# A change to a kernel

A Trainium2 kernel in raw Bass. Each change is traced through the code before it is run; then its result is given, and at the end why.

## The inputs

From the reference program:

~~~python
D_MODEL = 1024
BATCH = 1
SEQ = 512
DEPTH = 1
CHUNK = 64
HEAD_DIM = 64
N_HEADS_FOX = 8
N_HEADS_CHUNK = 8
WIDTH_FOX = N_HEADS_FOX * HEAD_DIM
WIDTH_CHUNK = N_HEADS_CHUNK * HEAD_DIM
LEFT_CHUNKS = 8
BAND_CHUNKS = LEFT_CHUNKS + 1
REL_CLIP = 128
Q_BLOCK = 128
D_FF = 2816
CONV_WIDTH = 3
LN_EPS = 1e-5
N_MOD = 6
PROJ_SIZES = (WIDTH_FOX, WIDTH_FOX, WIDTH_FOX, N_HEADS_FOX,
              WIDTH_CHUNK, WIDTH_CHUNK, WIDTH_CHUNK, D_MODEL, D_MODEL)
PROJ_COLS = sum(PROJ_SIZES)
DEPTH_2 = 2
N_MIXERS = 2
N_META = 16
N_HEADS = 16
QK_NOPE_DIM = 64
QK_ROPE_DIM = 32
QK_HEAD_DIM = QK_NOPE_DIM + QK_ROPE_DIM
V_HEAD_DIM = 64
Q_LORA_RANK = 384
KV_LORA_RANK = 256
ROPE_THETA = 10000.0
POOL_WINDOWS = (2, 4, 8, 16)
N_POOL_GROUPS = len(POOL_WINDOWS)
POOL_GROUP_DIM = D_MODEL // N_POOL_GROUPS
NORM_EPS = 1e-6
N_MLA_LAYERS = len(range(0, DEPTH_2, N_MIXERS))
N_POOL_LAYERS = DEPTH_2 - N_MLA_LAYERS
_drawn_inputs = setup_inputs
def setup_inputs(seed=0):
    out = dict(first_inputs(seed))
    for name, value in second_inputs(seed + 1).items():
        if name != "x":
            out[name + "_2"] = value
    return out
def setup_inputs(seed=0):
    import zlib
    import numpy as np
    out = dict(_drawn_inputs(seed))
    spreads = {}
    factors = {'rel_bias': 2.98, 'conv_b': 5.038, 'b_ada': 2.886, 'ffn_conv_b_2': 5.217}
    for name, (base, spread) in spreads.items():
        noise = np.random.default_rng([zlib.crc32(name.encode()), seed]).standard_normal(out[name].shape)
        drawn = base * np.exp(spread * noise) if base else spread * noise
        out[name] = __import__('jax').numpy.asarray(drawn.astype(out[name].dtype))
    for name, factor in factors.items():
        out[name] = (out[name] * factor).astype(out[name].dtype)
    return out
~~~

## The kernel

This version passes the check below. Parts that the changes do not touch are left out, as marked.

~~~python
from contextlib import ExitStack
import concourse.bass as bass
from concourse import mybir
P = 128
D = 1024
KD = D // P
S1 = 512
META = 16
S2 = S1 + META
H1 = 8
H2 = 16
FF = 2816
# ... lines 13 to 61 left out
def tiles_in(name, k, before=None):
    return sum(1 for n, _, p in BATCH[name][:before] for j in range(n) if (p + j) % 4 == k)
# ... lines 64 to 69 left out
def free_before(name, batch, i, g=0):
    k = (BATCH[name][batch][2] + i) % 4
    return g * tiles_in(name, k) + (FREE0[name][k] + tiles_in(name, k, batch) + i // 4)
# ... lines 73 to 102 left out
ADA_PE = (5, 6, 7)
ADA_DVE = KD - len(ADA_PE)
LAST_DVE = 5
def program(nc, xT, meta, stream, ada, vecs, consts, rel, rope, yT):
    with ExitStack() as ctx:
        def sb(name, cols, dt=F32):
            return ctx.enter_context(nc.sbuf_tensor(name, [P, cols], dt))
# ... lines 110 to 119 left out
        RS = sb("RS", S2)
# ... lines 121 to 129 left out
        cond = sb("cond", 8)
# ... lines 131 to 138 left out
        (ada1_w,) = region(("ada1_w", KD * D, F32))
        H_hi = sb("H_hi", KD * S2, F32R)
        H_lo = sb("H_lo", KD * S2, F32R)
        (_, QK, XC, ada_w, ada_acc) = region(
            ("shift", SHIFT, F32), ("QK", 16 * S1, F32), ("XC", KD * S2, F32), ("ada_w", KD * D, F32),
            ("ada_acc", D, F32))
# ... lines 145 to 166 left out
        z_all, band_w = region(("z_all", 5 * D, F32), ("band_w", 4 * P, F32))
# ... lines 168 to 179 left out
        def ada_rows_of(c, k):
            return (ada1_w if isinstance(c, int) and c == 1 else ada_w)[:, k * D:(k + 1) * D]
# ... lines 182 to 188 left out
        def ada_sum(c):
            return QK[:, 0:D] if isinstance(c, int) and c == 1 else ada_acc[:, :]
        ada_used, ada_pe, ada_mm, cond_ok = sem("ada_used"), sem("ada_pe"), sem("ada_mm"), sem("cond_ok")
# ... lines 192 to 286 left out
        def wait_y1(eng, name, s, k):
            if k < 4:
                wait_out(eng, name, 0, k, 0)
            elif s == 0:
# ... lines 291 to 299 left out
        def z_tile(i, m=None):
            return z_all[:, i * D:(i + 1) * D] if m is None else z_all[:, i * D + m * P:i * D + (m + 1) * P]
# ... lines 302 to 326 left out
        def wtile(t, slot, kk, m, cols=4):
            o = slot * BLK + (kk * cols + m) * P
# ... lines 329 to 335 left out
        def wait_tile(eng, name, bi, i, g=0):
# ... lines 337 to 343 left out
        def wait_out(eng, name, bi, i, g=0):
            eng.wait_ge(free[(BATCH[name][bi][2] + i) % 4], free_before(name, bi, i, g) + 2)
        def wait_half(eng, name, s, i):
# ... lines 347 to 349 left out
            elif name == "pool":
                eng.wait_ge(tail_ok[1], 6 + i + 1)
            elif m < 3:
# ... lines 353 to 363 left out
        class Chain:
            def __init__(self, eng, s):
                self.eng, self.s, self.base, self.k, self.g, self.per = eng, s, 0, 0, None, 0
            def done(self, ins):
                ins.then_inc(self.s, 1)
                self.k += 1
            def wait(self, back=0):
                n = self.base + self.k - back
                self.eng.wait_ge(self.s, n if self.g is None else self.g * self.per + n)
# ... lines 373 to 406 left out
        def o_psum2(par, late, sums=None):
            a, b = ((0, 256), (256, S2))[late]
            r = slice(0, P) if sums is None else slice(64 * (par ^ sums), 64 * (par ^ sums) + 64)
# ... lines 410 to 432 left out
        def rel_part1(t, p, par=None):
            o = (p % 2) * 512 + (par or 0) * 256
            return t[:, o:o + (512 if par is None else 256)]
# ... lines 436 to 449 left out
        def o_psum1(par=None):
            if par is not None:
# ... lines 452 to 457 left out
        def o_turned1(i=None):
            return PS[:, 3, S1:2 * S1] if i is None else PS[:, 3, S1 + i * QB:S1 + (i + 1) * QB]
# ... lines 460 to 464 left out
        def _(sp):
            for k in range(KD):
                sp.dma_start(X[:, k * S2 + META:(k + 1) * S2], xT[k]).then_inc(x_in[k], 16)
            def load_w(n, slot, at=None):
                if at is None:
# ... lines 470 to 473 left out
            def load_ada(n, slot):
                if isinstance(n, int) and n < KD:
                    pass
                elif isinstance(n, int) and n < 2 * KD:
                    sp.wait_ge(x_in[slot], 16)
                    sp.dma_start(ada1_w[:, slot * D:(slot + 1) * D],
                                 ada[ds(n, 1)].rearrange("a p c -> p (a c)")).then_inc(x_in[slot], 16)
                    return
                elif isinstance(n, int) and n < 3 * KD:
# ... lines 483 to 485 left out
                    else:
                        sp.wait_ge(ada_used, c * ADA_DVE + k + 1)
                else:
                    sp.wait_ge(ada_used, n + (2 * ADA_DVE - 3 * KD + 1))
                sp.dma_start(ada_w[:, slot * D:(slot + 1) * D],
# ... lines 491 to 530 left out
                    else:
                        sp.wait_ge(xh_ok[s], TAIL_N["down_c"] * KD + k + 1)
                    sp.dma_start(yT[k][:, a - META:b - META], X[:, k * S2 + a:k * S2 + b]).then_inc(out_done, 16)
            sp.wait_ge(out_done, 2 * 16 * KD)
        @block.tensor
        def _(pe):
            cnt_ = {"sq": 0, "norm": 0}
            pe.sem_inc(w_used, RING)
            pe.sem_inc(pt_full, 2)
            def spans(T, name=None):
                return [(0, S1, 0)] if T == S1 else [(*half(s, name), COL2) for s in range(2)]
            def mm3(out, w_h, w_l, x_h, x_l, cuts, start, stop):
                last = None
                for i, (w, x) in enumerate(((w_l, x_h), (w_h, x_l), (w_h, x_h))):
                    for a, b, c0 in cuts:
                        last = pe.matmul(out[:, c0 + a:c0 + b], w, x[:, a:b], start=start and i == 0,
                                         stop=stop and i == 2)
# ... lines 548 to 554 stand in the diff
                    kk = kks[bi_] if isinstance(kks, tuple) else kks
                    pe.wait_ge(w_lo_ok, n + (b + 1 + RING))
                    for m in range(tiles):
                        if bi_ == 0:
                            begin(name, bi, m, g)
                            if place is not None:
                                place(m)
                        for k in range(kk):
                            kt = done + k
                            if m == 0 and h_ready is not None:
                                pe.wait_ge(h_ready[0], h_ready[1] + kt + 1)
                            xh, xl = x(kt)
                            last = mm3(PS[:, (BATCH[name][bi][2] + m) % 4, :], wtile(w_hi, slot, k, m, cols),
                                       wtile(w_lo, slot, k, m, cols), xh, xl, spans(T, name), bi_ == 0 and k == 0,
                                       bi_ == len(blocks) - 1 and k == kk - 1)
                        if bi_ == len(blocks) - 1 and m < tiles - 1:
# ... lines 571 to 577 stand in the diff
                    for k in range(n):
                        pe.wait_ge(ready[k], 16)
                        x = src(k)
                        for a, b, c0 in spans(T):
                            last = pe.matmul(PS[:, 1, c0 + a:c0 + b], ones[:, :], x[:, a:b],
                                             start=k == 0, stop=k == n - 1)
                    last.then_inc(n_mean, 1)
                if cnt_["norm"] and square_of is None:
                    pe.wait_ge(n_rs, cnt_["norm"])
                cnt_["norm"] += 1
                for k in range(n):
                    cnt_["sq"] += 1
                    pe.wait_ge(n_sq, cnt_["sq"])
                    for a, b, c0 in spans(T):
                        square = square_of(k) if square_of is not None else ht(work, k % (4 if mean else 2), T)
                        last = pe.matmul(PS[:, bank, c0 + a:c0 + b], ones[:, :], square[:, a:b],
                                         start=k == 0, stop=k == n - 1)
# ... lines 595 to 674 left out
            def attention2():
# ... lines 676 to 731 left out
                for p in range(pairs):
                    for t in range(U):
# ... lines 734 to 736 left out
                        elif p + 1 < pairs:
# ... lines 738 to 740 left out
                        elif p + par:
# ... lines 742 to 753 left out
            def ada_turn(c):
                first = isinstance(c, int) and c < 2
                if first:
                    pe.wait_ge(cond_ok, 1)
                    for i, k in enumerate(ADA_PE):
                        wait_ada(pe, c, k)
                        ada_rows(c, ada_rows_of(c, k), cond[:, k:k + 1].to_broadcast([P, P]), i == 0, False)\
                            .then_inc(ada_pe, 1)
                    pe.wait_ge(ada_used, (c + 1) * ADA_DVE)
                else:
                    pe.wait_ge(ada_used, c * KD + (2 * ADA_DVE - KD))
                ada_rows(c, ada_sum(c), ones[:, :], not first, True).then_inc(ada_mm, 1)
            ada_turn(0)
            ada_turn(1)
            pe.wait_ge(vec_in, 16)
            pe.wait_ge(shift_ok, 2)
            pe.matmul(PS[:, 2, 512:512 + KD], ones[:, :], vec[:, VEC["ln1_b"]:VEC["ln1_b"] + KD], start=True, stop=True)\
              .then_inc(lnw_ok, 1)
# ... lines 772 to 778 stand in the diff
            pe.matmul(PS[:, 2, 512:512 + 2 * 64], ones[:, :], lnw[:, 0:2 * 64], start=True, stop=True).then_inc(lnw_ok, 1)
            with pe.Fori(0, 2) as g:
                for b in range(4):
                    slot = (BLK0["v"] + b) % RING
                    pe.wait_ge(w_lo_ok, g * 4 + (BLK0["v"] + b + 1 + RING))
                    for t in range(4):
                        if b == 0:
                            begin("v", 0, t, g)
                        for k in range(2):
                            kt = b * 2 + k
                            wr = slice(slot * BLK + k * 512, slot * BLK + k * 512 + 512)
                            hs = slice(kt * S2 + t * P, kt * S2 + t * P + P)
                            for j, (l, r) in enumerate(((H_lo, w_hi), (H_hi, w_lo), (H_hi, w_hi))):
                                last = pe.matmul(PS[:, t, 0:512], l[:, hs], r[:, wr],
                                                 start=kt == 0 and j == 0, stop=kt == 7 and j == 2)
                        if b == 3 and t < 3:
                            last.then_inc(full, 1)
# ... lines 796 to 804 left out
            with pe.Fori(0, 2) as g:
                n = g * 12 + BLK0["merge"]
                batch("merge", 0, g, n, range(0, 4), 4, 2, 4, hx(S1), S1)
                pe.wait_ge(o1_lo, FOX1)
                batch("merge", 1, g, n, range(4, 6), 4, 2, 4, ox("fox"), S1)
                batch("merge", 2, g, n, range(6, 10), 4, 2, 4, hx(S1), S1)
                pe.wait_ge(o1_lo, PAIRS1)
                batch("merge", 3, g, n, range(10, 12), 4, 2, 4, ox("chunk"), S1)
            def mgx(k):
                return mg_hi[:, k * S1:(k + 1) * S1], mg_lo[:, k * S1:(k + 1) * S1]
            batch("out", 0, 0, BLK0["out"], range(4), 4, 2, 4, mgx, S1, (ml_ok, 4))
# ... lines 816 to 819 left out
            def half_block(name, b, s, rows, k0, x, start, stop, begin_tile=None, told=0, teller=None, h_wait=None,
# ... lines 821 to 825 left out
                for m in range(4):
                    if begin_tile is not None:
                        begin_tile(m)
                    for k in range(rows):
                        if m == 0 and h_wait is not None:
                            h_wait(k0 + k)
                        xh, xl = x(k0 + k)
                        last = mm3(PS[:, m, :], wtile(w_h, slot, k, m), wtile(w_l, slot, k, m), xh, xl,
                                   [(*half(s, name), COL2)] if cuts is None else cuts, start and k == 0,
# ... lines 835 to 837 left out
                    if aside is not None:
                        aside(m)
                return last
            def last_pair(name, s, k0, x, h_wait, cuts=None):
# ... lines 842 to 848 left out
                for m in range(4):
                    for i in range(2):
                        for k in range(2):
# ... lines 852 to 855 left out
                            last = mm3(PS[:, m, :], wtile(h_w[i], at[i], k, m), wtile(l_w[i], at[i], k, m), xh, xl,
                                       [(*half(s, name), COL2)] if cuts is None else cuts, False, i == 1 and k == 1)
# ... lines 858 to 883 left out
            def spread(name, s, i):
                l = NORMS1[name]
                pe.wait_ge(dg1_ok, 2 * value1(l, s, i))
                pe.matmul(spread1(i, s), ones[:, :], diag1(i, s), start=True, stop=True).then_inc(row1_ok, 1)
            def spread_means(name, s):
                spread(name, s, 0)
                if name == "out":
                    spread(name, s, 1)
            def spread_last(name, s):
                if name == "out":
                    spread(name, s, 3)
                spread(name, s, 4)
            def tail1(name, x, rows, ready):
# ... lines 897 to 914 left out
                def beside(b, m):
                    if b == 0 and m < 2:
                        sums_y(name, 0, 4 * m, 4 * m + 4)
                    elif b == 0 and m == 3:
                        spread_means(name, 0)
                    elif b == 1 and m == 3:
                        sums_squares(name, 0, 0, 4)
                    elif b == 2 and m == 0:
                        sums_squares(name, 0, 4, KD)
                    elif b == 2 and m == 3:
                        spread(name, 0, 2)
                for s in range(2):
                    done = r0
                    for i in range(4):
                        b = nb - 4 + i
                        last = half_block(name, nb + b, s, rows[b], done, x, b == 0, i == 3,
                                          begin_tile=(lambda m: begin(name, 0, m, 1)) if b == 0 else None,
                                          told=(4 - s) * (i == 3), teller=tl1_ok, h_wait=ready, cuts=[CUTS1[s]],
                                          aside=(lambda m: beside(i, m)) if s else None)
                        if s:
                            last.then_inc(w_used, 1)
# ... lines 936 to 951 stand in the diff
                        if s:
                            begin(name, 0, m, 0)
                    def h_wait(k):
                        pe.wait_ge(hh1_ok, tile1(l, s, k))
                    for b in range(2 if s else 4):
                        last = half_block(name, b, s, 2, 2 * b, x, b == 0, b == 3,
                                          begin_tile=begin_tile if b == 0 else None,
                                          h_wait=h_wait, cuts=None if cuts is None else [cuts[s]],
                                          aside=None if s else (lambda m: beside(b, m)))
                        if s:
# ... lines 962 to 969 stand in the diff
                j, n = TAIL_N[name], TAILS[name][1]
                bank_free(name, 0, s)
                if n == 4:
                    pe.wait_ge(sum4_ok, (1, 2, None, 3)[j])
                    pe.matmul(psum_half(0, s, name), ones[:, :], hf(RS, 0, s, name), start=True, stop=False)
                for m in range(n):
                    pe.wait_ge(sqm_ok[s], TAIL0[name] + m + 1)
                    last = pe.matmul(psum_half(0, s, name), ones[:, :], hf(work if n == 4 else sqx, m, s, name),
                                     start=n == 8 and m == 0, stop=m == n - 1)
                last.then_inc(sum_ok[s], 1)
            def sum_square(name, s, m):
                if m == 0:
                    bank_free(name, 0, s)
                    pe.wait_ge(sum4_ok, (1, 2, None, 3)[TAIL_N[name]])
                    pe.matmul(psum_half(0, s, name), ones[:, :], hf(RS, 0, s, name), start=True, stop=False)
                pe.wait_ge(sqm_ok[s], TAIL0[name] + m + 1)
# ... lines 986 to 1005 left out
            def sum_x_squares(name, s, tiles=range(KD)):
                for k in tiles:
# ... lines 1008 to 1045 left out
            def head(name, before, s, h_base):
                def h_wait(k):
                    pe.wait_ge(hh_ok[s], h_base + k + 1)
                for b in range(2 if s else 4):
                    def begin_tile(m):
                        if s == 0:
                            bank_free(before, m, 0)
# ... lines 1053 to 1056 left out
                    if s == 0 and b == 2:
                        sum_x_squares(before, 1)
# ... lines 1059 to 1062 left out
            def pool_rows(i, k):
# ... lines 1064 to 1070 left out
                elif i < 4 and k == KD - 1:
# ... lines 1072 to 1080 left out
            def pool_tiles(s):
                for k in range(KD):
# ... lines 1083 to 1085 left out
                    for i in ((3, 4) if s else (1, 2)):
                        if s and k == 0:
                            z_out(pe, i - 2)
                        elif s == 0 and k == 0:
                            bank_free("down_b", z_psum(i), 0)
                        elif s == 0 and k == 4:
# ... lines 1092 to 1109 left out
            def pool_half(s):
# ... lines 1111 to 1113 left out
                for m in range(8):
                    if s == 0 and m >= 2:
                        pe.wait_ge(mo_a, TAIL0["pool"] + m - 2 + 1)
                    elif s and m == 2:
                        pe.wait_ge(mo_a, TAIL0["pool"] + 8)
                    elif s and m >= 3:
# ... lines 1120 to 1151 left out
            with pe.Fori(1, 11) as g:
                batch("up_a", 0, g, g * 4 + BLK0["up_a"], range(4), 4, 2, 4, hx1, S1)
# ... lines 1154 to 1156 left out
            batch("down_a", 0, 0, BLK0["down_a"], range(12), 4, DOWN_ROWS, 4, mid(S1), S1, (midl_ok, 1))
# ... lines 1158 to 1163 left out
            batch("dqkv", 1, 0, BLK0["dqkv"], range(4, 6), 2, 4, 2, hx(S2), S2, between=q_squares)
# ... lines 1165 to 1216 left out
            def ffn2(up, down, mid0):
                with pe.Fori(1, 11) as g:
                    batch(up, 0, g, g * 4 + BLK0[up], range(4), 4, 2, 4, hx(S2), S2)
                batch(down, 0, 0, BLK0[down], range(12), 4, DOWN_ROWS, 4, mid(S2), S2, (midl_ok, mid0 + 1))
# ... lines 1221 to 1224 left out
            batch("wo", 0, 0, BLK0["wo"], range(4), 4, 2, 4, ox2, S2, (o_lo, 0), None, wo_place)
# ... lines 1226 to 1239 left out
        def _(gp):
# ... lines 1241 to 1247 left out
            def lower_pieces(name, a=0, b=RING, told=True):
                for n in range(BLK0[name] + a, BLK0[name] + b):
                    gp.wait_ge(w_hi_ok, n + 1)
                    for j in range(4):
                        o = slice(n % RING * BLK + j * 256, n % RING * BLK + (j + 1) * 256)
                        ins = gp.tensor_tensor(w_lo[:, o], w_raw[:, o], w_hi[:, o].bitcast(F32), ALU.subtract)
                    if told:
                        ins.then_inc(w_lo_ok, 1)
                if not told:
                    ins.then_inc(pieces_ok, 1)
# ... lines 1258 to 1311 left out
            def lower_doubled(n):
# ... lines 1313 to 1315 left out
                for i, ((lo, _), (_, raw), (hi, _)) in enumerate(parts):
                    ins = gp.tensor_tensor(lo, raw, hi.bitcast(F32), ALU.subtract)
                    if i == 3:
                        ins.then_inc(w_lo_ok, 1)
# ... lines 1320 to 1411 left out
        def _(act_):
# ... lines 1413 to 1419 left out
            def upper(name, b, g=0):
# ... lines 1421 to 1425 left out
                if isinstance(g, int) and BLK0["uq"] <= n + g * per < BLK0["uk"]:
                    for i, ((out, _), (_, raw)) in enumerate(zip(doubled(w_hi, n, slot), doubled(w_raw, n, slot))):
                        ins = copy(out, raw)
                        if i == 3:
                            ins.then_inc(w_hi_ok, 1)
# ... lines 1431 to 1433 left out
            def stage(name, g=0, take=None, done=0):
                b = RING + done
                for bi, (_, end, _) in enumerate(BATCH[name]):
# ... lines 1437 to 1439 left out
                    if take is not None:
# ... lines 1441 to 1444 left out
            def loop(name, turns, take=None, per=0):
                with act_.Fori(0, turns) as g:
                    chain.turn(g, per)
                    stage(name, g, None if take is None else lambda bi: take(g, bi))
                chain.end(turns)
# ... lines 1450 to 1464 left out
            def deviation(n, T, eps, bank=0, t=None):
                ln, r0 = t if t is not None else (ht(work, 2, T), ht(work, 3, T))
# ... lines 1467 to 1485 left out
            def upper_ahead(before, name, i):
# ... lines 1487 to 1489 left out
                act_.wait_ge(w_used, BLK0[before] + 1 + RING)
# ... lines 1491 to 1495 left out
            def next_upper(name, i):
                upper(name, NB[name] + i, 1)
# ... lines 1498 to 1505 left out
            def root(s, c, name=None):
                act_.wait_ge(sum_ok[s], c)
                act_.activation(hf(work, 2, s, name), psum_half((c + 1) % 2, s, name), ACT.Ln, bias=v1("eps", 1),
                                scale=1.0 / D).then_inc(ln2_ok[s], 1)
# ... lines 1510 to 1512 left out
            def square_x(name, s, tiles=range(KD)):
                for k in tiles:
# ... lines 1515 to 1519 left out
            def grow_pool(b):
# ... lines 1521 to 1523 left out
                for kk in range(4):
                    w = w_raw[:, slot * BLK + kk * 256:slot * BLK + (kk + 1) * 256]
                    ins = copy(w, w, v1("mix_pre", KD + 4 * b + kk))
                ins.then_inc(w_hi_ok, 1)
            def root_pool(s):
                act_.wait_ge(sum_ok[s], 4)
                act_.activation(zcol(s, 1), zstat(s), ACT.Ln, bias=v1("eps", 1), scale=1.0 / D).then_inc(ln2_ok[s], 1)
# ... lines 1531 to 1545 left out
            def split(n, T, hi, scale=None, shift=None):
                for k in range(n):
                    cnt_["t"] += 1
                    act_.wait_ge(t_ok, cnt_["t"])
                    if scale is not None:
# ... lines 1551 to 1645 left out
            def ffn(up, down, T, layer, mid0, behind_first=None, behind_up=None):
                a = FIRST.get(down, 0)
                def take(g, u, behind_taps=None):
# ... lines 1649 to 1655 left out
                    if behind_taps is not None:
# ... lines 1657 to 1688 left out
            def root1(l, s, second):
                n = 7 * l + (5 if second else 2)
                act_.wait_ge(stat1_ok[s], n)
                if second:
                    act_.activation(col1(s, 12), col1(s, 10), ACT.Ln).then_inc(stat1_ok[s], 1)
                else:
                    act_.activation(col1(s, 4), stat1(s, 4), ACT.Ln, bias=v1("eps", 0), scale=1.0 / D)\
                        .then_inc(stat1_ok[s], 1)
                act_.wait_ge(stat1_ok[s], n + 1)
                ln, r0 = (12, 13) if second else (4, 5)
                act_.activation(col1(s, r0), col1(s, ln), ACT.Exp, scale=-0.5).then_inc(stat1_ok[s], 1)
            def take_row1(l, s, i):
                act_.wait_ge(row1_ok, value1(l, s, i))
                to = {2: h1(RS, 0, s), 3: gate[:, s * HALF1:(s + 1) * HALF1], 4: h1(work, 3, s)}[i]
                copy(to, spread1(i, s)).then_inc(rc1_ok, 1)
# ... lines 1704 to 1706 left out
                act_.activation(x, x, ACT.Identity, bias=v1("ln2_b", k), scale=v1("ln2_g", k)).then_inc(xp1_ok, 1)
            def grow_first():
                for k in range(KD):
                    act_.activation(x1(k), x1(k), ACT.Identity, bias=flat1(k)[1], scale=ALPHA).then_inc(xp1_ok, 1)
            def round1(l, s, k):
                act_.wait_ge(t1_ok, tile1(l, s, k))
                w = h1(work, k % 2, s)
                if l == 0:
                    chain.done(act_.activation(w, w, ACT.Identity, bias=mod[:, 24 + k:25 + k], scale=modp[:, 32 + k:33 + k]))
                    chain.wait()
                copy(h1(H_hi, k, s), w).then_inc(hi1_ok, 1)
            def norm1(name):
                l = NORMS1[name]
                for s in range(2):
                    if s == 0:
                        squares1(l, 0)
                        if l:
# ... lines 1724 to 1731 stand in the diff
                        affine1(s, 0)
                    take_row1(l, s, 4)
# ... lines 1734 to 1746 stand in the diff
                        if s == 0 and 3 <= k < 7:
                            squares1(l, 1, (2 * k - 6, 2 * k - 5))
            act_.dma_start(vec[:, :], vecs).then_inc(vec_in, 16)
            act_.dma_start(ident[:, :], consts[:, 0:P]).then_inc(cst_in, 16)
            act_.dma_start(work[:, 0:2 * P], consts[:, P:]).then_inc(cst_in, 16)
            act_.wait_ge(vec_in, 16)
            act_.activation(cond[:, :], vec[:, VEC["c"]:VEC["c"] + KD], ACT.Silu).then_inc(cond_ok, 1)
            log_and_exp()
            upper("qk", 0)
            norm(KD, S1, 0, lambda k: ht(XC, k), None, True)
            for b in range(1, RING - 1):
                upper("qk", b)
            cnt_["t"] += KD
            act_.wait_ge(shift_ok, 2)
            for k in range(KD):
                act_.wait_ge(t_ok, k + 1)
                act_.activation(ht(H_hi, k), ht(XC, k), ACT.Identity, bias=mod[:, k:k + 1]).then_inc(t_hi, 1)
# ... lines 1764 to 1782 left out
            act_.wait_ge(ada_used, 2 * ADA_DVE + 4 * KD)
# ... lines 1784 to 1793 left out
            loop("v", 2, take_v)
# ... lines 1795 to 1808 left out
            loop("merge", 2, take_merge)
# ... lines 1810 to 1918 left out
            next_upper("down_b", 2)
            next_upper("down_b", 3)
# ... lines 1921 to 1949 left out
        def _(v):
# ... lines 1951 to 1958 left out
            def loop(turns, per, body):
                with v.Fori(0, turns) as g:
                    chain.turn(g, per)
                    body(g)
                chain.end(turns)
# ... lines 1964 to 1969 left out
            def norm(n, T, eps, src=None, xc=None, bank=0, t=None):
                if xc is not None:
                    less_mean(n, T, src, xc)
                cnt_["r0"] += 1
                a, b, r0 = t if t is not None else (ht(work, 0, T), ht(work, 1, T), ht(work, 3, T))
# ... lines 1975 to 1988 left out
                            v.wait_ge(h_ok, cnt_["hi"])
                        make(k, ht(work, k % 2, T)).then_inc(t_ok, 1)
                    if k:
                        cnt_["hi"] += 1
                        v.wait_ge(t_hi, cnt_["hi"])
                        v.tensor_tensor(lo(k - 1), ht(work, (k - 1) % 2, T), hi(k - 1).bitcast(F32), ALU.subtract)\
                            .then_inc(h_ok, 1)
            v.memset(ones[:, :], 1.0).then_inc(set_up, 1)
            v.memset(F_bf[:, :], 0.0).then_inc(set_up, 1)
            v.wait_ge(cst_in, 32)
            for t, src in ((ident_bf, ident[:, :]), (causal_bf, work[:, 0:P]), (chunk_bf, work[:, P:2 * P]),
                           (ident_r, ident[:, :])):
                v.tensor_copy(t[:, :], src).then_inc(set_up, 1)
            def ada_part(c, g=None, ks=None):
                for k in ks if ks is not None else range(ADA_DVE if g is None else KD):
                    if g is None:
# ... lines 2005 to 2011 stand in the diff
                        if g is None:
# ... lines 2013 to 2019 stand in the diff
                if isinstance(part, int):
                    m, mp = (t[:, part * 8:part * 8 + 8] for t in (mod, modp))
                else:
                    m, mp = (t[:, ds(part * 8, 8)] for t in (mod, modp))
                for i in range(2):
                    if i:
                        chain.done(ins)
                    s = PS[:, ada_slot(c) + i, 512:1024].rearrange("p (m c) -> p m c", c=P)[:, :, 0]
                    if isinstance(part, int):
                        o = part * 8 + i * 4
                        ins = v.tensor_tensor(mod[:, o:o + 4], s, vec[:, VEC["b_ada"] + o:VEC["b_ada"] + o + 4], ALU.add)
                    else:
                        ins = v.tensor_tensor(mod[:, ds(part * 8 + i * 4, 4)], s,
                                              vec[:, ds(part * 8 + (VEC["b_ada"] + i * 4), 4)], ALU.add)
                if told is not None:
                    ins.then_inc(told, 1)
                    v.wait_ge(told, c + 1)
                else:
                    chain.done(ins)
                chain.wait()
                chain.done(v.tensor_scalar(mp, m, 1.0, None, ALU.add))
# ... lines 2041 to 2043 left out
            less_mean(KD, S1, x1, lambda k: ht(XC, k))
            ada_part(0)
            norm(KD, S1, LN_EPS)
            ada_part(1, None, range(2))
            ada_out(0, ADA_ORDER[0], shift_ok)
            ada_part(1, None, range(2, ADA_DVE))
# ... lines 2050 to 2053 left out
            def weigh_xc(k):
                x = ht(XC, k)
                v.scalar_tensor_tensor(x, x, modp[:, 8 + k:9 + k], RS[:, 0:S1], ALU.mult, ALU.mult).then_inc(t_ok, 1)
            def lower_h(k):
                cnt_["hi"] += 1
                v.wait_ge(t_hi, cnt_["hi"])
                v.scalar_tensor_tensor(hl(k), ht(XC, k), mod[:, k:k + 1], hh(k).bitcast(F32), ALU.add, ALU.subtract)\
                    .then_inc(h_ok, 1)
            for k in range(4):
                weigh_xc(k)
            ada_out(1, ADA_ORDER[1], shift_ok)
            weigh_xc(4)
            for k in range(4):
                lower_h(k)
            weigh_xc(5)
            lower_h(4)
            weigh_xc(6)
            lower_h(5)
# ... lines 2072 to 2081 stand in the diff
            chain.wait()
            chain.done(v.tensor_scalar(lnc[:, 17:18], lnc[:, 16:17], -1.0 / D, None, ALU.mult))
            chain.wait()
            flat = lnc[:, 18:18 + KD]
            chain.done(v.tensor_scalar(flat, vec[:, VEC["ln1_b"]:VEC["ln1_b"] + KD], lnc[:, 17:18], None, ALU.add))
            chain.wait()
            chain.done(v.tensor_scalar(lnc[:, 18 + KD:18 + 2 * KD], flat, ALPHA, None, ALU.mult))
            for l in range(2):
                g = vec[:, VEC[("ln1_g", "ln2_g")[l]]:VEC[("ln1_g", "ln2_g")[l]] + KD]
                b = vec[:, VEC["ln2_b"]:VEC["ln2_b"] + KD] if l else flat
                v.tensor_copy(lnw_of(l, 1), g).then_inc(lnw_ok, 1)
                v.tensor_tensor(lnw_of(l, 2), g, b, ALU.mult).then_inc(lnw_ok, 1)
                v.tensor_tensor(lnw_of(l, 5), g, g, ALU.mult).then_inc(lnw_ok, 1)
                v.tensor_tensor(lnw_of(l, 6), b, b, ALU.mult).then_inc(lnw_ok, 1)
            wait_tile(v, "forget", 0, 0)
            fa, fb = work[0:8, 2 * S2:2 * S2 + S1], work[0:8, 3 * S2:3 * S2 + S1]
            v.tensor_scalar(fa, PS[0:8, 3, 0:S1], vec[0:8, VEC["b_f"]:VEC["b_f"] + 1], None, ALU.add)\
# ... lines 2099 to 2110 left out
            chain.done(v.tensor_scalar(lnc[:, 0:16], lnc[:, 0:16], 1.0 / D, None, ALU.mult))
# ... lines 2112 to 2187 left out
            def attention2():
# ... lines 2189 to 2216 left out
                def step(p, t, first, last):
# ... lines 2218 to 2220 left out
                    elif pos == 0 and par:
                        weights(p, t - 1, first)
                    elif pos == 0 and not first:
# ... lines 2224 to 2226 left out
                    elif not last:
# ... lines 2228 to 2258 left out
            loop(2, 0, take_merge)
# ... lines 2260 to 2277 left out
            def means1(l, s):
                v.wait_ge(stat1_ok[s], 7 * l + 1)
                chain.done(v.tensor_scalar(col1(s, 0), stat1(s, 0), -1.0 / D, None, ALU.mult))
# ... lines 2281 to 2285 left out
                chain.done(v.scalar_tensor_tensor(col1(s, 1), stat1(s, 1), -1.0 / D, col1(s, 7), ALU.mult, ALU.subtract))
# ... lines 2287 to 2289 left out
                chain.done(v.scalar_tensor_tensor(col1(s, 2), stat1(s, 2), 1.0 / D, col1(s, 8), ALU.mult, ALU.add))
# ... lines 2291 to 2313 left out
            def deviation1(l, s):
                var, mixed, w, r = col1(s, 3), col1(s, 8), col1(s, 6), col1(s, 9)
                v.wait_ge(stat1_ok[s], 7 * l + 3)
                chain.done(v.tensor_scalar(var, stat1(s, 4), 1.0 / D, LN_EPS, ALU.mult, ALU.add))
                if l == 0:
                    chain.done(v.scalar_tensor_tensor(w, col1(s, 1), -1.0, col1(s, 1), ALU.mult, ALU.mult))
                    chain.wait()
                    chain.done(v.scalar_tensor_tensor(mixed, stat1(s, 5), 1.0 / D, w, ALU.mult, ALU.add))
                else:
                    chain.done(v.tensor_scalar(mixed, stat1(s, 5), 1.0 / D, None, ALU.mult))
# ... lines 2324 to 2341 left out
            def second1(l, s):
                v.wait_ge(stat1_ok[s], 7 * l + 7)
                newton(s, 13, 10, 14)
                diagonal(s, 4, 14)
# ... lines 2346 to 2351 left out
            def make1(l, s, k):
# ... lines 2353 to 2357 left out
                if l == 0:
                    v.wait_ge(z1_ok, tile1(l, s, k))
                    ins = v.scalar_tensor_tensor(w, x, flat1(k)[0], r, ALU.add, ALU.mult)
                else:
                    v.wait_ge(xp1_ok, KD + KD * s + k + 1)
                    ins = v.scalar_tensor_tensor(w, x, v1("mix_pre", k), r, ALU.mult, ALU.mult)
                ins.then_inc(t1_ok, 1)
            def lower1(l, s, k):
                v.wait_ge(hi1_ok, tile1(l, s, k))
                w, hi, lo = h1(work, k % 2, s), h1(H_hi, k, s).bitcast(F32), h1(H_lo, k, s)
                v.tensor_tensor(lo, w, hi, ALU.subtract).then_inc(hh1_ok, 1)
            def norm1(name, part):
                l = NORMS1[name]
                take_half1(name, part, 0)
                means1(l, 0)
                centre1(l, 0)
                for s in range(2):
                    if l == 0 and s == 0:
                        gain1(0)
# ... lines 2377 to 2384 stand in the diff
                        take_half1(name, part, 1)
                    for k in range(KD + 1):
                        if k < KD:
# ... lines 2388 to 2396 stand in the diff
                        if s == 0 and l == 0 and k in (6, 7):
                            gain1(1, range(4 * k - 24, 4 * k - 20))
            def add_means():
                v.wait_ge(rc1_ok, taken1(0, 1, 3))
                for k in range(KD):
                    v.wait_ge(xp1_ok, k + 1)
                    v.tensor_tensor(x1(k), x1(k), gate[:, 0:S1], ALU.add).then_inc(xa_ok, 1)
                v.wait_ge(xa_ok, 2 * KD)
            def ffn(up, T, layer, y0, mid0, a=0):
                def body(g, psum=lambda m: psumT(m, T)):
                    for j in range(2):
                        for tap in range(2):
                            for m in (2 * j, 2 * j + 1):
                                if tap == 0:
                                    v.wait_ge(y_ok, g * 4 + (y0 + m + 1))
                                elif m == 2 * j:
                                    chain.wait()
# ... lines 2414 to 2417 left out
                                ins = v.scalar_tensor_tensor(y[:, b:], u[:, b - s:T - s], w, y[:, b:], ALU.mult, ALU.add)
                                chain.done(ins) if tap == 0 else ins.then_inc(free[m], 1)
# ... lines 2420 to 2437 left out
                else:
                    loop(11, 4, body)
# ... lines 2440 to 2446 left out
            v.tensor_scalar(RS[:, 144:160], RS[:, 128:144], 1.0 / D, RMS_EPS, ALU.mult, ALU.add).then_inc(meta_ok, 1)
# ... lines 2448 to 2473 left out
            def root(s, c, name=None):
                a_, b_, r0 = (hf(work, i, s, name) for i in (0, 1, 3))
                v.wait_ge(ln2_ok[s], c)
                chain.done(v.tensor_scalar(b_, psum_half((c + 1) % 2, s, name), 1.0 / D, RMS_EPS, ALU.mult, ALU.add))
# ... lines 2478 to 2530 left out
            def make_bands():
# ... lines 2532 to 2542 left out
                for g in range(4):
# ... lines 2544 to 2553 left out
                    ins = v.tensor_tensor(band0(g), cut_of(g), ones_of(0)[:, 16:32], ALU.subtract)
                    if g < 3:
                        chain.done(ins)
                    else:
                        ins.then_inc(band_ok, 1)
            def root_pool(s):
                v.wait_ge(ln2_ok[s], 4)
                chain.done(v.tensor_scalar(zcol(s, 0), zstat(s), 1.0 / D, RMS_EPS, ALU.mult, ALU.add))
# ... lines 2562 to 2569 left out
            def widen():
                chain.done(v.memset(band_w[:, :], 0.0))
                chain.wait()
                for g in range(4):
# ... lines 2574 to 2576 left out
                    ins = v.tensor_copy(front(g)[0:META, 16:32], band(g)[0:META, 16:32])
                    if g < 3:
                        chain.done(ins)
                    else:
                        ins.then_inc(band_ok, 1)
# ... lines 2582 to 2701 left out
def weight_stream(np, w):
# ... lines 2703 to 2723 left out
    def ffn(up, down):
        a, b = (up[:, i * FF:(i + 1) * FF].reshape(D, KF, P) for i in range(2))
        both = np.stack([a, b], 2).reshape(D, 2 * FF)
# ... lines 2727 to 2736 left out
    z = np.zeros((D, ROPE), np.float32)
# ... lines 2738 to 2756 left out
def vector_table(np, w):
    t = np.zeros((P, NVEC), np.float32)
    def put(name, cols):
        t[:, VEC[name]:VEC[name] + cols.shape[1]] = cols
# ... lines 2761 to 2783 left out
def kernel(**inputs):
# ... lines 2785 to 2798 left out
    arrays = {
# ... lines 2800 to 2802 left out
        "ada": np.concatenate([rows(w["w_ada"][0][:, part * D:(part + 1) * D]) for part in ADA_ORDER]),
# ... lines 2804 to 2814 left out
    return np.ascontiguousarray(got.reshape(D, S1).T)[None]
~~~

## The check

Each version is built for the chip and then run in the instruction-level simulator with its race detector on. The run must end, and the outputs must be finite and agree with the reference within bounds. A version can fail by a data race, a semaphore race, a deadlock, NaN or inf, wrong values, a read of memory that it has not written, or a refusal by the build. The simulator fills memory that was never written with NaN and refuses most reads of bytes that still belong to an earlier tile.

## Change 1, to the kernel above

~~~diff
--- before.py
+++ after.py
@@ -548,7 +548,8 @@
                 return last
             def begin(name, batch, i, g):
                 pe.wait_ge(free[(BATCH[name][batch][2] + i) % 4], free_before(name, batch, i, g) + 1)
-            def batch(name, bi, g, n, blocks, tiles, kks, cols, x, T, h_ready=None, between=None, place=None):
+            def batch(name, bi, g, n, blocks, tiles, kks, cols, x, T, h_ready=None, between=None, place=None,
+                      between_at=0):
                 done = 0
                 for bi_, b in enumerate(blocks):
                     slot = (BLK0[name] + b) % RING
@@ -571,7 +572,7 @@
                             last.then_inc(full, 1)
                     last.then_inc(w_used, 1)
                     done += kk
-                    if between is not None and bi_ == 0:
+                    if between is not None and bi_ == between_at:
                         between()
             def norm(n, T, ready, mean, src, bank=0, square_of=None):
                 if mean:
@@ -772,7 +773,7 @@
             batch("qk", 0, 0, BLK0["qk"], range(4), 4, 2, 4, hx(S1), S1, (h_ok, 0))
             with pe.Fori(0, 3) as g:
                 batch("qk", 0, g + 1, g * 4 + (BLK0["qk"] + 4), range(4), 4, 2, 4, hx(S1), S1,
-                      between=lambda: ada_turn(g + 2))
+                      between=lambda: ada_turn(g + 2), between_at=1)
             ada_turn(5)
             batch("forget", 0, 0, BLK0["forget"], [0], 1, 8, 1, hx(S1), S1)
             pe.wait_ge(lnw_ok, 9)
@@ -936,16 +937,21 @@
                         done += rows[b]
                 spread_last(name, 0)
                 sums_y(name, 1, 0, KD)
-                spread_means(name, 1)
             def head1(name, before, x, cuts=None):
                 l = NORMS1[before]
                 def beside(b, m):
-                    if b == 1 and m == 3:
+                    if b == 0 and m == 0:
+                        spread(before, 1, 0)
+                    elif b == 0 and m == 1 and before == "out":
+                        spread(before, 1, 1)
+                    elif b == 1 and m == 3:
                         sums_squares(before, 1, 0, 4)
-                    elif b == 2 and m == 1:
+                    elif b == 2 and m == 0:
                         sums_squares(before, 1, 4, KD)
+                    elif b == 3 and m == 0:
+                        spread(before, 1, 2)
                     elif b == 3 and m == 2:
-                        spread(before, 1, 2)
+                        spread(before, 1, 3 if before == "out" else 4)
                 for s in range(2):
                     def begin_tile(m):
                         pe.wait_ge(rc1_ok, taken1(l, s, 4))
@@ -962,8 +968,8 @@
                             last.then_inc(w_used, 1)
                     if s:
                         last_pair(name, s, 4, x, h_wait, None if cuts is None else [cuts[s]])
-                    if s == 0:
-                        spread_last(before, 1)
+                    if s == 0 and before == "out":
+                        spread(before, 1, 4)
             def bank_free(name, slot, s):
                 wait_half_out(pe, name, s, TAILS[name][1] - 4 + slot)
             def sum_squares(name, s):
@@ -1724,8 +1730,8 @@
                             next_upper(name, 0)
                             next_upper(name, 1)
                     root1(l, s, 0)
+                    root1(l, s, 1)
                     take_row1(l, s, 2)
-                    root1(l, s, 1)
                     if l == 0:
                         take_row1(l, s, 3)
                     else:
@@ -1734,13 +1740,13 @@
                     if l:
                         affine1(s, 1)
                         affine1(s, 2)
-                    if s == 0 and l:
-                        next_upper(name, 2)
                     for k in range(KD):
                         round1(l, s, k)
+                        if s == 0 and l and k == 1:
+                            next_upper(name, 2)
                         if l and k + 3 < KD:
                             affine1(s, k + 3)
-                        if s == 0 and l and k == 1:
+                        if s == 0 and l and k == 3:
                             next_upper(name, 3)
                         if s and l == 0 and k == 5:
                             upper("up_a", RING)
@@ -2005,7 +2011,9 @@
                         wait_ada(v, c, k)
                     else:
                         v.wait_ge(ada_in[k], g * 16 + 16 * c)
-                    w, a = ada_rows_of(c, k), ada_sum(c if g is None else g + 2)
+                        if k == 0:
+                            v.wait_ge(ada_used, g * KD + 2 * ADA_DVE)
+                    w, a = ada_rows_of(c, k), ada_sum(c) if g is None else XC[:, 0:D]
                     if k == 0:
                         ins = v.tensor_scalar(a, w, cond[:, 0:1], None, ALU.mult)
                     else:
@@ -2013,7 +2021,8 @@
                             v.wait_ge(ada_used, c * ADA_DVE + k)
                         else:
                             v.wait_ge(ada_used, g * KD + (2 * ADA_DVE + k))
-                        ins = v.scalar_tensor_tensor(a, w, cond[:, k:k + 1], a, ALU.mult, ALU.add)
+                        to = ada_acc[:, :] if g is not None and k == KD - 1 else a
+                        ins = v.scalar_tensor_tensor(to, w, cond[:, k:k + 1], a, ALU.mult, ALU.add)
                     ins.then_inc(ada_used, 1)
             def ada_out(c, part, told=None):
                 v.wait_ge(ada_mm, c + 1)
@@ -2072,10 +2081,13 @@
             weigh_xc(7)
             lower_h(6)
             lower_h(7)
-            def take_qk(g):
-                ada_part(2, g)
+            ada_part(2, 0)
+            def next_part(g):
+                ada_part(2, g + 1, range(KD - 1))
                 ada_out(g + 2, g + 2)
-            loop(4, 3, take_qk)
+                ada_part(2, g + 1, (KD - 1,))
+            loop(3, 3, next_part)
+            ada_out(5, 5)
             chain.done(v.memset(lnw[:, :], 1.0))
             v.wait_ge(lnw_ok, 1)
             chain.done(v.tensor_reduce(lnc[:, 16:17], PS[:, 2, 512:512 + KD], AX.X, ALU.add))
@@ -2377,8 +2389,8 @@
                     deviation1(l, s)
                     if l == 0:
                         chain.wait()
+                    second1(l, s)
                     over1(l, s, 0)
-                    second1(l, s)
                     over1(l, s, 1)
                     over1(l, s, 2)
                     if s == 0:
@@ -2388,9 +2400,10 @@
                             make1(l, s, k)
                         if k + 3 < KD:
                             over1(l, s, k + 3)
-                        if k:
+                        if k and not (s == 0 and k == 2):
                             lower1(l, s, k - 1)
                         if s == 0 and k == 1:
+                            lower1(l, s, 1)
                             means1(l, 1)
                         if s == 0 and 2 <= k < 6:
                             centre1(l, 1, (2 * k - 4, 2 * k - 3))
~~~

### Trace

1. Hunks in order.
 a. `batch` gains `between_at=0`, which picks the block after which `between()` runs. The qk loop passes 1, so `ada_turn(g + 2)` moves from behind its first block to behind its second.
 b. `tail1` drops `spread_means(name, 1)`. `head1` now issues the half-1 spreads: row 0 at (b,m)=(0,0), row 1 at (0,1) for "out", squares 4..7 at (2,0), row 2 at (3,0), row 3 (out) or 4 (else) at (3,2), and row 4 for out after half 0. It touches `row1_ok`, `dg1_ok` and the `spread1` PSUM.
 c. ScalarE: `root1(l, s, 1)` goes ahead of `take_row1(l, s, 2)`. `next_upper` 2 and 3 move behind rounds 1 and 3.
 d. VectorE: dynamic ada turns accumulate in `XC[:, 0:D]`; only k=7 writes `ada_acc`. k=0 gains a wait. Turn 2 is peeled, the loop has 3 turns, and `ada_out(5, 5)` follows it.
 e. VectorE: `second1` precedes `over1(l, s, 0)`. `lower1(l, 0, 1)` moves ahead of `means1(l, 1)`.

2. `ada_used` counts. Turns 0 and 1 give 2*5=10. `ada_part(2, 0)`: k=0 waits 10, k=1 waits 11, k=7 waits 17 and brings 18. PE `ada_turn(2)` waits `c * KD + (2 * ADA_DVE - KD)` = 18, which matches. Loop trip g=0 calls `ada_part(2, 1, range(7))`: k=0 waits 18, k=6 waits 24, leaving 25; k=7 then waits 25 and brings 26, which `ada_turn(3)` expects. Last trip g=2: k=0 waits 34, k=7 waits 41, brings 42. PE turn 5 waits 42, and so does ScalarE's `2 * ADA_DVE + 4 * KD`. All agree.

3. `ada_in[k]` waits are g*16+32: 32, 48, 64, 80 for turns 2 to 5. Turn 1 loads go to `x_in`, so turn 2 is the second count of 16. The load for turn 3, slot 0 is n=24 and waits 24+10-24+1=11, that is after k=0 of turn 2 has completed. Slot 7 (n=31) waits 18. No load overtakes its slot's reader, and no DMA count can be filled by a later load.

4. Who else holds `XC[:, 0:1024]`? That range covers tile 0 and most of tile 1. ScalarE's reads produce `t_hi`, and each `lower_h(k)` waits `t_hi` before its own read. All eight `lower_h` calls precede `ada_part(2, 0)`. The VectorE reads of tiles 0 and 1 lie many instructions earlier, and the write follows an instruction wait. Inside a turn each read of XC waits for the preceding `ada_used`. The k=0 rewrite waits for the previous k=7, which read XC. Buffers laid over XC are in left-out lines; the ScalarE wait of 42 before the v stage still covers the last XC access, since k=7 of turn 5 is the 42nd increment.

5. Is `ada_acc` overwritten while PE reads it? Turn 3's k=7 stands after `ada_out(g + 2, g + 2)` with g=0, which waits `ada_mm` 3, raised when turn 2's matmuls complete. Turn 2's k=7 follows `ada_out(0, ...)`, which waited `ada_mm` 1; turn 1 used QK. The ones matmul reads a complete sum because 18, 26, 34 and 42 are reached only by k=7. PSUM: `ada_turn(3)` may write only at 26, after `ada_out(2)`'s `chain.wait()` confirmed its read. Ordered.

6. Chain counts: `ada_out` with told=None gives 1+1+1=3, so `loop(3, 3, ...)` gives 9 and the peeled call 3, again 12 in total. `ada_out(5, 5)` takes the integer branch, columns 40 to 47, the same as the dynamic form at 5. PE already calls `ada_turn(5)` with an integer.

7. Could moving the ada turn make a cycle? PE runs blocks 4 and 5, then needs 18; turn 2's sum depends on loads only. `ada_out(2)` now waits behind turn 3's k=0..6, whose loads need 11..17, all from turn 2. PE does not need `ada_out(2)` until 26. Turn 4's slot-7 load needs 26, hence PE past block 5 instead of block 4. The SP loop's interleaving is left out; block 5 is one of the earliest loads and n=39 two turns later, so nothing printed forms a cycle. The qk sums lie in columns 0:512 and the ada rows in 512:1024, so a start flag clears another bank, as the Trainium skill's PSUM page describes for the zero region.

8. Spreads for half 1. For "out" the order was 0,1,2,3,4 and remains so: (0,0), (0,1), (3,0), (3,2), after the half. Otherwise 0,2,4 in both. Each `row1_ok` increment keeps its index.

9. Deadlock at (0,0)? PE waits there for the diagonal from `means1(l, 1)`, having passed `h_wait(0)` and `h_wait(1)`. VectorE at k=1: `make1(1)`, `over1(4)`, `lower1(0)`, new `lower1(1)`, then `means1`. The latter needs `stat1_ok[1]` 7l+1, from `sums_y(name, 1, 0, KD)`, already issued. At k=2 `centre1` may need row 0 from PE; PE needs only tiles 0 and 1, both lowered. Without the early `lower1(1)` this would be a cycle; with it, it closes. `lower1` runs at k=1 (tiles 0,1), skips k=2, then 2..7: each once. `make1(3)` reuses the work slot after `lower1(1)`.

10. ScalarE: `round1(1)` now precedes `next_upper(name, 2)`, so `lower1(1)` does not hang on that weight block. PE needs block 2 after block 1, whose tiles 2 and 3 need `round1(3)`; `next_upper(3)` follows it. Half 0 of the head raises no `w_used`, and these uppers need only tail increments. Squares 4..7 come from ScalarE k=5,6, which need `make1` to 6; VectorE reaches that without PE passing (2,0).

11. (3,0) waits for row 2's diagonal from `deviation1(l, 1)`. That needs the squares of (1,3) and (2,0), plus ScalarE's `root1(l, 1, 0)`; all lie behind PE. `second1` waits 7l+7. ScalarE's second root waits 7l+5 from `deviation1` and needs no `take_row1`. So (3,2) can be met for row 4 too. `begin_tile` for s=1 waits `taken1(l, 1, 4)`, after the last spread.

12. Is row 4 still kept off row 2's or 3's bank? Formerly ScalarE's second root followed `take_row1(l, s, 2)`, so row 4's diagonal implied row 2 was read. That order is gone: spread 4 can run while ScalarE copies row 2 or 3. The skill's PSUM page makes a PE write beside a ScalarE read in one bank and quadrant a collision. `spread1` is left out. At "out", row 3's spread could already run beside `take_row1(2)`, so rows 2 and 3 look to be kept apart; for row 4 against row 2 no printed line decides. Likewise the placement of rows 0 and 1 beside head tiles is unseen, though row 2 of half 1 already ran inside head half 0.

13. Weighing: counts, chain totals and the wait graph all close, and the moves come in matched pairs (k=7 split out, `lower1(1)` advanced, `second1` advanced). The riskiest new access is spread 4 beside ScalarE's copy of row 2, with no printed closing line. The riskiest printed one is `ada_acc` at k=7, closed by `v.wait_ge(ada_mm, c + 1)`. The forecast is a pass, with a bank race as the leading alternative.

Verdict before the run: it passes the check (chance of passing: 73 in 100).

### Result

The version passed the check. It also gave the right result on a Trainium2 chip.

## Why change 1 passed

A near version failed with a data race:

~~~text
RaceCondition: Single-core race (core 0)
WRITE(XC) without proper synchronization with prior op READ(XC) which is DVE instruction #58, but this WRITE is only synchronized with DVE instructions through #57.
Prior Instruction I-13311 : DVE TensorScalarPtr wait:S[ada_used]>=17 out=[dt.float32@ada_acc_set:[[1024, 128], [1, 1024]]] in=[dt.float32@ada_w_set+7168:[[8192, 128], [1, 1024]], dt.float32@cond_set+7:[[8, 128], [1, 1]], dt.float32@XC_set:[[4224, 128], [1, 1024]]] op0=AluOpType.mult reverse0=False op1=AluOpType.add reverse1=False apply_transpose=False is_tensor_scalar_addr=False is_scalar_tensor_tensor=True is_tensor_tensor_scan=False negate_second_output=False  update:S[ada_used]++1
[cut]
~~~

From that version to this one:

~~~diff
--- before.py
+++ after.py
@@ -2012,4 +2012,6 @@
                     else:
                         v.wait_ge(ada_in[k], g * 16 + 16 * c)
+                        if k == 0:
+                            v.wait_ge(ada_used, g * KD + 2 * ADA_DVE)
                     w, a = ada_rows_of(c, k), ada_sum(c) if g is None else XC[:, 0:D]
                     if k == 0:
~~~

The fragile place is `XC[:, 0:D]`, which turns 2 to 5 on VectorE all use for their partial sums. The k=7 step of a turn reads XC and writes `ada_acc`. The next turn's k=0 then overwrites XC from `w` and `cond` alone, so no data it reads makes it wait for that k=7.

The near version lacks only `if k == 0:` and `v.wait_ge(ada_used, g * KD + 2 * ADA_DVE)`. Its message names the prior reader: wait `ada_used` >= 17, output `ada_acc`, third input XC. Since 2*5 + 7 = 17, this is k=7 of turn 2, and its completion brings 18. The write is named only as `WRITE(XC)`. Likely it is the `v.tensor_scalar` of turn 3, k=0. It was synchronized through #57, while the reader is #58.

With the line, turn 3 (g=1) waits for 8 + 10 = 18, so k=7 has completed. Turns 4 and 5 wait for 26 and 34 in the same way.

The rule comes from the message: program order on VectorE does not order a write after an earlier read. The Trainium skill's VectorE page says only that its pipeline drain does not make a same-engine read-after-write safe; this pair is a write after a read. The other buffer, `ada_acc`, is kept by `v.wait_ge(ada_mm, c + 1)` before its next k=7.

The trace in hindsight. The forecast was right. Step 4 decided it: "The k=0 rewrite waits for the previous k=7, which read XC". The counts 18, 26, 34 and 42 recount correctly.

Step 4 closed the older XC reads on "many instructions earlier", which orders nothing. What orders them is that `weigh_xc(7)` follows `lower_h(5)`, ScalarE waits `t_ok` before raising `t_hi`, and `lower_h(7)` waits `t_hi`.

Step 9's "Without the early `lower1(1)` this would be a cycle" has no printed support: at k=2 the older order also ran `lower1(l, s, 1)` before `centre1`. Not run.

Steps 7, 8, 11 and 12 rested partly on left-out lines. The simulator run reports no fault in the bank question of step 12. The correct chip result does not prove that no collision is possible.

To carry over. When a change makes one VectorE scratch buffer serve successive accumulations, check that the first write of each round comes behind a semaphore wait that covers the completion of the previous round's last read (or, for a read on VectorE itself, an explicit drain), even on the same engine.
